# A change to a kernel

A Trainium2 kernel in raw Bass. Each change is traced through the code before it is run; then its result is given, and at the end why.

## The inputs

From the reference program:

~~~python
D_MODEL = 1024
BATCH = 1
SEQ = 512
DEPTH = 2
CTX_LEN = 256
GRID_W = 64
HEAD_DIM = 64
Q_BLOCK = 128
ROPE_BASE = 10000.0
EPS = 1e-6
NEG_INF = -1e30
WIN = 128
A_HEADS = 8
A_KV_HEADS = 2
A_GROUP = A_HEADS // A_KV_HEADS
B_HEADS = 4
B_NOPE = 64
B_ROPE = 32
B_V = 64
B_Q_RANK = 256
B_KV_RANK = 128
C_HEADS = 4
C_DH = 32
C_V = 2 * C_DH
A_WIDTH = A_HEADS * HEAD_DIM
B_WIDTH = B_HEADS * B_V
C_WIDTH = C_HEADS * C_V
MIX_WIDTH = A_WIDTH + B_WIDTH + C_WIDTH
IN_SPLITS = (A_HEADS * HEAD_DIM, A_KV_HEADS * HEAD_DIM, A_KV_HEADS * HEAD_DIM,
             B_Q_RANK, B_KV_RANK, B_ROPE,
             C_HEADS * 2 * C_DH, C_HEADS * 2 * C_DH, C_HEADS * C_V)
IN_WIDTH = sum(IN_SPLITS)
N_EXPERTS = 16
EC_FACTOR = 2
D_EXPERT = 512
kernel_name = "hybrid_parallel_heads_diffusion_block"
_drawn_inputs = setup_inputs
def setup_inputs(seed: int = 0) -> dict:
    key = jax.random.key(seed)
    ks = jax.random.split(key, 25)
    def nrm(k, shape, s):
        return jax.random.normal(k, shape, jnp.float32) * s
    def gain(k, shape):
        return 1.0 + nrm(k, shape, 0.02)
    return {
        "x": nrm(ks[0], (BATCH, SEQ, D_MODEL), 1.0),
        "c": nrm(ks[1], (BATCH, D_MODEL), 1.0),
        "ctx": nrm(ks[2], (BATCH, CTX_LEN, D_MODEL), 1.0),
        "c_ctx": nrm(ks[3], (D_MODEL,), 1.0),
        "norm1": gain(ks[4], (DEPTH, D_MODEL)),
        "norm2": gain(ks[5], (DEPTH, D_MODEL)),
        "w_ada": nrm(ks[6], (DEPTH, D_MODEL, 6 * D_MODEL), 0.5 * D_MODEL ** -0.5),
        "b_ada": nrm(ks[7], (DEPTH, 6 * D_MODEL), 0.02),
        "w_in": nrm(ks[8], (DEPTH, D_MODEL, IN_WIDTH), D_MODEL ** -0.5),
        "sink": nrm(ks[9], (DEPTH, A_HEADS), 0.5),
        "mla_q_norm": gain(ks[10], (DEPTH, B_Q_RANK)),
        "w_uq": nrm(ks[11], (DEPTH, B_Q_RANK, B_HEADS * (B_NOPE + B_ROPE)), B_Q_RANK ** -0.5),
        "mla_kv_norm": gain(ks[12], (DEPTH, B_KV_RANK)),
        "w_ukv": nrm(ks[13], (DEPTH, B_KV_RANK, B_HEADS * (B_NOPE + B_V)), B_KV_RANK ** -0.5),
        "lam_q1": nrm(ks[14], (DEPTH, C_DH), 0.1),
        "lam_k1": nrm(ks[15], (DEPTH, C_DH), 0.1),
        "lam_q2": nrm(ks[16], (DEPTH, C_DH), 0.1),
        "lam_k2": nrm(ks[17], (DEPTH, C_DH), 0.1),
        "diff_norm": gain(ks[18], (DEPTH, C_V)),
        "w_out": nrm(ks[19], (DEPTH, MIX_WIDTH, D_MODEL), MIX_WIDTH ** -0.5),
        "w_router": nrm(ks[20], (DEPTH, D_MODEL, N_EXPERTS), D_MODEL ** -0.5),
        "w_gate": nrm(ks[21], (DEPTH, N_EXPERTS, D_MODEL, D_EXPERT), D_MODEL ** -0.5),
        "w_up": nrm(ks[22], (DEPTH, N_EXPERTS, D_MODEL, D_EXPERT), D_MODEL ** -0.5),
        "w_down": nrm(ks[23], (DEPTH, N_EXPERTS, D_EXPERT, D_MODEL), D_EXPERT ** -0.5),
        "final_norm": gain(ks[24], (D_MODEL,)),
    }
def setup_inputs(seed=0):
    import zlib
    import numpy as np
    out = dict(_drawn_inputs(seed))
    spreads = {}
    factors = {'norm1': 8.0,
     'norm2': 6.01,
     'sink': 8.0,
     'mla_q_norm': 8.0,
     'mla_kv_norm': 8.0,
     'lam_q1': 8.0,
     'lam_k1': 7.033,
     'lam_q2': 5.636,
     'lam_k2': 3.757,
     'diff_norm': 8.0,
     'final_norm': 2.85}
    for name, (base, spread) in spreads.items():
        noise = np.random.default_rng([zlib.crc32(name.encode()), seed]).standard_normal(out[name].shape)
        drawn = base * np.exp(spread * noise) if base else spread * noise
        out[name] = jnp.asarray(drawn.astype(out[name].dtype))
    for name, factor in factors.items():
        out[name] = (out[name] * factor).astype(out[name].dtype)
    return out
~~~

## The kernel

This version passes the check below. Parts that the changes do not touch are left out, as marked.

~~~python
from contextlib import ExitStack
import numpy as np
import concourse.bass as bass
from concourse import mybir
F32 = mybir.dt.float32
U32 = mybir.dt.uint32
ALU = mybir.AluOpType
ACT = mybir.ActivationFunctionType
AX_X = mybir.AxisListType.X
P = 128
D = 1024
KT = D // P
SEQ, CTX = 512, 256
TOK = SEQ + CTX
LT, CT = SEQ // P, CTX // P
NT = LT + CT
# ... lines 17 to 21 left out
A_HEADS, A_KV, HD = 8, 2, 64
B_HEADS, B_NOPE, B_ROPE, B_V, B_QR, B_KVR = 4, 64, 32, 64, 256, 128
B_QK = B_NOPE + B_ROPE
C_HEADS, C_DH, C_V = 4, 32, 64
# ... lines 26 to 29 left out
NE, FE = 16, 512
CAP_L, CAP_C = 2 * SEQ // NE, 2 * CTX // NE
# ... lines 32 to 39 left out
NI = A_HEADS + B_HEADS + C_HEADS
# ... lines 41 to 47 left out
def shape_constants():
# ... lines 49 to 56 left out
    for c0, s0, rot in ((K_CA, K_SA, HD), (K_CB, K_SB, B_ROPE)):
        nf = rot // 4
        inv = (np.float32(ROPE_BASE) ** (-np.arange(nf, dtype=np.float32) / np.float32(nf))).astype(np.float32)
        for t in range(LT):
            tok = t * P + np.arange(P)
            for axis, pos in enumerate((tok // GRID_W, tok % GRID_W)):
# ... lines 63 to 65 left out
                k[:, c0 + o:c0 + o + 2 * nf] = np.concatenate([cos, cos], 1)
# ... lines 67 to 70 left out
def nq(l):
    return NT if l < DEPTH - 1 else LT
def wait_in_loop(eng, regs, known, count, *waits):
    values = []
    for reg, (sem, value) in zip(regs, waits):
        if not isinstance(value, int):
            eng.reg_mov(reg, value)
            value = eng.snap(reg)
        values.append((sem, value))
    eng.wait_ge(known, count)
    for sem, value in values:
        eng.wait_ge(sem, value)
class Steps:
# ... lines 84 to 92 stand in the diff
    elif kind == "A":
        lat = list(range(max(0, qi - 1), min(LT - 1, qi + 1) + 1))
    else:
        lat = list(range(LT))
    c0 = SEQ - P * len(lat)
    return [(t, c0 + P * n) for n, t in enumerate(lat)] + [(LT + c, SEQ + P * c) for c in range(CT)]
def act_share(n):
    return min(4, n - 1)
def keys_only(l, t):
    return l == DEPTH - 1 and t >= LT
def chunk_cols(l, t, ch):
    a, b = IN_CHUNK[ch]
    if keys_only(l, t):
        b = {0: a, 1: CQ, 2: QD, 3: b}[ch]
    return a, b
def small_uses(l, t):
    return [0, 2, 4, 5, 7] if keys_only(l, t) else list(range(8))
MAIN = [(l, t, ch) for l in range(DEPTH) for t in range(NT) for ch in range(NCH)]
SMALL = [(l, t, u) for l in range(DEPTH) for t in range(NT) for u in small_uses(l, t)]
def main_count(l, t, ch):
    return sum(1 for m in MAIN if m <= (l, t, ch) and chunk_cols(*m)[1] > chunk_cols(*m)[0])
def small_count(l, t, u=7):
    return sum(1 for m in SMALL if m <= (l, t, u))
def small_before(l, t, u):
    return max([n + 1 for n, m in enumerate(SMALL) if m < (l, t, u) and m[2] % 2 == u % 2], default=0)
def tile_before(l, t, k=1):
    n = l * NT + t - k
    return n // NT, n % NT
# ... lines 121 to 134 left out
def build(nc, x, c, ctx_in, c_ctx, norm1, norm2, w_ada, b_ada, w_in, sink, q_norm, w_uq, kv_norm, w_ukv,
# ... lines 136 to 140 left out
    def sem(name):
        return es.enter_context(nc.semaphore(name))
    x_s = nc.dram_tensor("x_s", (TOK, D), F32).ap()
    h2_s = nc.dram_tensor("h2_s", (TOK, D), F32).ap()
# ... lines 145 to 147 left out
    store = sb("store", NBLK * TOK + TOK + 2 * 2 * TOK)
    work = sb("work", 7744)
# ... lines 150 to 171 left out
    ps = es.enter_context(nc.psum_tensor("ps", [P, 8, 512], F32))
# ... lines 173 to 180 left out
    qk_t = store[:, 0:NBLK * TOK].rearrange("p (b t) -> p b t", b=NBLK)
    o = NBLK * TOK
    va = store[:, o:o + TOK].rearrange("p (t n) -> p t n", t=NT)
    vb = store[:, o + TOK:o + 3 * TOK].rearrange("p (t n) -> p t n", t=NT)
    vc = store[:, o + 3 * TOK:o + 5 * TOK].rearrange("p (t n) -> p t n", t=NT)
# ... lines 186 to 192 left out
    h_t = [work[:, n * D:(n + 1) * D].rearrange("p (k t) -> p k t", k=KT) for n in range(2)]
    pt = [work[:, 2048 + n * IN_W:2048 + (n + 1) * IN_W] for n in range(2)]
    o = 2048 + 2 * IN_W
    c_t = work[:, o:o + 384].rearrange("p (k t) -> p k t", k=3)
    q96 = work[:, o + 384:o + 768].rearrange("p (h d) -> p h d", h=B_HEADS)
    k96 = work[:, o + 768:o + 1152].rearrange("p (h d) -> p h d", h=B_HEADS)
    rtmp = work[:, o + 1152:o + 1152 + 640]
    pw = TOK + 8
    prob = [work[:, n * pw:(n + 1) * pw] for n in range(3)]
    o = 3 * pw
    prob_t = [work[:, o + n * TOK:o + (n + 1) * TOK].rearrange("p (b t) -> p b t", b=NT) for n in range(4)]
    o += 4 * TOK
    ob = [work[:, o + n * D:o + (n + 1) * D] for n in range(2)]
    ov = [hx[:, n * P:(n + 1) * P] for n in range(2)]
    csq = hx[:, 2 * P:2 * P + 256]
    g1 = work[:, 0:2 * D].rearrange("p (i n) -> p i n", i=2)
    h2_t = work[:, 2 * D:3 * D].rearrange("p (k t) -> p k t", k=KT)
# ... lines 210 to 215 stand in the diff
    tmpo = work[:, 5 * D:5 * D + 512]
    fgain = work[:, 0:D]
    fx = [work[:, (1 + t) * D:(2 + t) * D] for t in range(LT)]
    ss, msq, rstd = st[:, 0:2], st[:, 2:4], st[:, 4:6]
    ss2, ms2, rs2 = st[:, 6:8], st[:, 8:10], st[:, 10:12]
    mx, negm = st[:, 12:14], st[:, 14:34]
    sums, rinv = st[:, 34:54], st[:, 62:78]
    r1, cc = st[:, 78:82], st[:, 82:86]
    css, cms, crs = st[:, 94:98], st[:, 98:102], st[:, 102:106]
    fss, fms, frs = st[:, 110:114], st[:, 114:118], st[:, 118:122]
    rmx, rsum, rrec = st[:, 106:107], st[:, 107:108], st[:, 108:109]
    c_in, consts_in, cols_in, sink_in = sem("c_in"), sem("consts_in"), sem("cols_in"), sem("sink_in")
    ring_in = [sem(f"ring_in{n}") for n in range(NSLOT)]
    qz_in, spare_in = sem("qz_in"), sem("spare_in")
    mod_init, mod_stored = sem("mod_init"), sem("mod_stored")
    modc_in, wproj_in = sem("modc_in"), sem("wproj_in")
    g1_in, g2_in = sem("g1_in"), sem("g2_in")
    x_first = sem("x_first")
    x_in = [sem(f"x_in{n}") for n in range(2)]
    xo_in = [sem(f"xo_in{n}") for n in range(2)]
    xg_in = [sem(f"xg_in{n}") for n in range(2)]
    fgain_in, fx_in = sem("fgain_in"), [sem(f"fx_in{t}") for t in range(LT)]
    fss_done, fms_done, frs_done = sem("fss_done"), sem("fms_done"), sem("frs_done")
    xs_stored, h2_stored, scattered, out_stored = (
        sem("xs_stored"), sem("h2_stored"), sem("scattered"), sem("out_stored"))
    pool_did, act_did, dve_did = sem("pool_did"), sem("act_did"), sem("dve_did")
    zeroed, csil_e, csil_done, first_cols = sem("zeroed"), sem("csil_e"), sem("csil_done"), sem("first_cols")
    lam_e, lam_p = sem("lam_e"), sem("lam_p")
    ada_mm, ada_row, ada_sum, ada_out = sem("ada_mm"), sem("ada_row"), sem("ada_sum"), sem("ada_out")
    modc_done = sem("modc_done")
    sumsq, ms_done, rstd_done, xhat, t1_mm, h_done = (
        sem("sumsq"), sem("ms_done"), sem("rstd_done"), sem("xhat"), sem("t1_mm"), sem("h_done"))
    main_mm, main_ev, sq2, ms2_done, rs2_done, cqn = (
        sem("main_mm"), sem("main_ev"), sem("sq2"), sem("ms2_done"), sem("rs2_done"), sem("cqn"))
    small_mm, small_ev, rope_ac, rope_b = sem("small_mm"), sem("small_ev"), sem("rope_ac"), sem("rope_b")
    sink_done, qz_done, s_mm, neg_done, exp_done, comb = (
        sem("sink_done"), sem("qz_done"), sem("s_mm"), sem("neg_done"), sem("exp_done"), sem("comb"))
    t_mm, pta_ev, ptd_ev = sem("t_mm"), sem("pta_ev"), sem("ptd_ev")
    pv_mm, ov_ev, back_mm, o_ev = sem("pv_mm"), sem("ov_ev"), sem("back_mm"), sem("o_ev")
    cms_done, crs_done, on_done, ot_mm, ota_ev, otd_ev = (
        sem("cms_done"), sem("crs_done"), sem("on_done"), sem("ot_mm"), sem("ota_ev"), sem("otd_ev"))
    wo_mm, xo_done, lg_mm, rmax_done, rexp_done, aff_done, at_mm, at_ev = (
        sem("wo_mm"), sem("xo_done"), sem("lg_mm"), sem("rmax_done"), sem("rexp_done"), sem("aff_done"),
        sem("at_mm"), sem("at_ev"))
    top_done, gt_mm, gv_done, gi_done = sem("top_done"), sem("gt_mm"), sem("gv_done"), sem("gi_done")
    xgt_mm, xgt_ev, gate_mm, silu_done, up_mm, hid_done = (
        sem("xgt_mm"), sem("xgt_ev"), sem("gate_mm"), sem("silu_done"), sem("up_mm"), sem("hid_done"))
    hidt_mm, hidt_ev, down_mm, y_done, out_done = (
        sem("hidt_mm"), sem("hidt_ev"), sem("down_mm"), sem("y_done"), sem("out_done"))
# ... lines 265 to 268 left out
    def wait_slot(eng, item):
        r = place[item]
        eng.wait_ge(ring_in[r % NSLOT], 16 * (r // NSLOT + 1))
    def tile_no(l, t):
        return l * NT + t
    def step_no(l, qi, j):
        return (l * NT + qi) * NS + j
    def item_no(l, qi, i):
        return (l * NT + qi) * NI + i
    def pair_no(l, qi, i):
        return item_no(l, qi, i) // 2
    def pair_behind(l, qi, i, k):
        n = qi * NI // 2 + i // 2 - k
        return (n // (NI // 2), n % (NI // 2) * 2) if n >= 0 else None
    def wait_x(eng, g):
        if g:
            eng.wait_ge(x_in[g % 2], 16 * (g // 2 + g % 2))
        else:
            eng.wait_ge(x_first, 16)
# ... lines 288 to 306 left out
    with nc.Block() as block:
        @block.sync
        def _(sp):
# ... lines 310 to 318 left out
            def freed(item):
# ... lines 320 to 322 left out
                elif kind == "in":
                    sp.wait_ge(main_mm, main_count(l, NT - 1, n))
                elif kind == "out":
                    sp.wait_ge(wo_mm, 2 * tile_no(l, nq(l) - 1) + n + 1)
# ... lines 327 to 332 left out
            def load(r):
# ... lines 334 to 338 left out
                else:
                    src, width = source(plan[r])
                    dst = slot(r)[:, 0:KT * width].rearrange("p (k n) -> p k n", k=KT)
                    sp.dma_start(dst, src).then_inc(ring_in[r % NSLOT], 16)
# ... lines 343 to 359 left out
            for l in range(DEPTH - 1):
# ... lines 361 to 364 left out
                with sp.Fori(0, (NE - LOOP_E) // BODY) as it:
                    for b in range(BODY):
                        e = BODY * it + (LOOP_E + b)
                        for n, (kind, src, back, seen) in enumerate((
# ... lines 369 to 372 left out
                            sp.wait_ge(back, e + (l * NE + seen))
                            w = {"d": w_down, "g": w_gate, "u": w_up}[kind][l, bass.ds(e + src, 1)]
# ... lines 375 to 381 left out
            for n, (kind, half_, dst, landed, _, _) in enumerate(PAIR_SLOTS):
                if kind == "u":
                    sp.wait_ge(pv_mm, pair_no(DEPTH - 1, LT - 1, NI - 1) + 1)
                else:
                    freed(plan[R - NSLOT + (n if kind == "g" else n - 2)])
                sp.dma_start(dst, expert_weights(kind, DEPTH - 1, half_)).then_inc(landed, 16)
            with sp.Fori(0, PAIRS - 1) as it:
                for n, (kind, half_, dst, landed, _, read) in enumerate(PAIR_SLOTS):
# ... lines 390 to 394 left out
                    sp.dma_start(dst, w.rearrange("e (p k) n -> (e p) (k n)", k=k)).then_inc(landed, 16)
            sp.wait_ge(gt_mm, DEPTH)
            sp.dma_start(fgain, final_norm.partition_broadcast(P)).then_inc(fgain_in, 16)
            sp.wait_ge(scattered, 16 * NE * DEPTH)
            for t in range(LT):
                sp.dma_start(fx[t], x_s[t * P:(t + 1) * P, :]).then_inc(fx_in[t], 16)
            for t in range(LT):
                sp.wait_ge(out_done, t + 1)
                sp.dma_start(out[0, t * P:(t + 1) * P, :], fx[t]).then_inc(out_stored, 16)
            sp.wait_ge(out_stored, 16 * LT)
        @block.gpsimd
        def _(pool):
            own = Steps(pool, pool_did)
            counts = [pool.alloc_register(f"pool_count{n}") for n in range(2)]
            def power(dst, src, n):
                return pool.tensor_tensor(dst, src, half[:, 0:n], ALU.pow)
            pool.memset(half[:], -0.5).then_inc(zeroed, 1)
            pool.memset(csil[:], 0.0).then_inc(zeroed, 1)
            pool.memset(qz[:], 0.0).then_inc(zeroed, 1)
            col = "(p k) -> p k"
            def projection_weights(l):
                with nc.allow_non_contiguous_dma(reason="a few columns"):
                    pool.dma_start(wuq[:].rearrange("p (k n) -> p k n", k=2),
                                   w_uq[l].rearrange("(p k) n -> p k n", k=2)).then_inc(wproj_in, 16)
                    pool.dma_start(wukv[:], w_ukv[l]).then_inc(wproj_in, 16)
                    pool.dma_start(gcol[:, 0:2], q_norm[l].rearrange(col, k=2)).then_inc(wproj_in, 16)
                    pool.dma_start(gcol[:, 2:3], kv_norm[l].rearrange(col, k=1)).then_inc(wproj_in, 16)
                    pool.dma_start(dgain[:], diff_norm[l].partition_broadcast(P)).then_inc(wproj_in, 16)
                    for n, v in enumerate((lam_q1, lam_k1, lam_q2, lam_k2)):
                        pool.dma_start(lamb[:, n * C_DH:(n + 1) * C_DH],
                                       v[l].partition_broadcast(P)).then_inc(wproj_in, 16)
# ... lines 426 to 431 left out
            def modulation_columns(l, part):
                for n in range(2):
                    for i in range(2):
                        m = 3 * part + n
                        pool.dma_start(modc[:, ((2 * part + n) * 2 + i) * KT:((2 * part + n) * 2 + i + 1) * KT],
                                       mod_s[l, i, m * D:(m + 1) * D].rearrange(col, k=KT)).then_inc(modc_in, 16)
            def load_x(l, t):
                pool.dma_start(xt[:, (t % 2) * D:(t % 2 + 1) * D], tile_rows(l, t)).then_inc(x_in[t % 2], 16)
# ... lines 440 to 446 left out
            def norm_power(n):
                pool.wait_ge(ms_done, n + 1)
                power(rstd[:, n % 2:n % 2 + 1], msq[:, n % 2:n % 2 + 1], 1).then_inc(rstd_done, 1)
            def tile_rows(l, t):
                if l:
                    return x_s[t * P:(t + 1) * P, :]
                return x[0, t * P:(t + 1) * P, :] if t < LT else ctx_in[0, (t - LT) * P:(t - LT + 1) * P, :]
            norms = 0
            for l in range(DEPTH):
                if l == 0:
                    norm_power(0)
# ... lines 458 to 485 stand in the diff
                        pool.wait_ge(s_mm, step_no(pl, pq, NS - 1) + 1)
                    z = qz[:, (g % 2) * 16 * P:(g % 2 + 1) * 16 * P].rearrange("p (h t) -> p h t", h=16)
                    cols = slice(qi * P, (qi + 1) * P)
                    for k in range(2):
                        own.did(pool.tensor_copy(z[64 * k:64 * k + 64, 4 * k:4 * k + 4, :],
                                                 qk_t[64 * k:64 * k + 64, B_AQ:B_AQ + 4, cols]))
                    for r in range(4):
                        last = pool.tensor_copy(z[32 * r:32 * r + 32, 8 + r:16:4, :],
                                                qk_t[32 * r:32 * r + 32, B_CQ:B_CQ + 2, cols])
# ... lines 495 to 504 stand in the diff
                        if n is not None:
                            store_modulation(n)
                    pool.wait_ge(cms_done, g + 1)
                    power(crs, cms, 4).then_inc(crs_done, 1)
                pool.wait_ge(mod_stored, 16 * (len(ada_items) - ADA_FIRST))
                modulation_columns(l, 1)
                pool.wait_ge(otd_ev, len([a for a in ATT if a[0] <= l]))
                pool.wait_ge(ota_ev, len([a for a in ATT if a[0] <= l]))
                for i in range(2):
# ... lines 514 to 516 left out
                for t in range(nq(l) + 1):
                    g = tile_no(l, t)
                    if t < nq(l):
                        pool.wait_ge(xhat, norms + max(0, t - 1))
# ... lines 521 to 523 left out
                    if t >= 1:
                        g = tile_no(l, t - 1)
# ... lines 526 to 528 left out
                        norm_power(norms + t - 1)
                        pool.wait_ge(xhat, norms + t)
                        pool.dma_start(h2_s[(t - 1) * P:t * P, :], hx[:]).then_inc(h2_stored, 16)
                norms += nq(l)
                pool.wait_ge(wo_mm, 2 * tile_no(l, nq(l) - 1) + 2)
                pool.dma_start(g2[0:CAP_L, :], mod_s[l, 0, 5 * D:6 * D].partition_broadcast(CAP_L)).then_inc(g2_in, 16)
                more, i = (CAP_C, 1) if nq(l) > LT else (CAP_L, 0)
                pool.dma_start(g2[CAP_L:CAP_L + more, :],
                               mod_s[l, i, 5 * D:6 * D].partition_broadcast(more)).then_inc(g2_in, 16)
                pool.wait_ge(h2_stored, 16 * (tile_no(l, nq(l) - 1) + 1))
                pool.wait_ge(xs_stored, 16 * (tile_no(l, nq(l) - 1) + 1))
                pool.wait_ge(gi_done, l + 1)
                rows = CAP_L + (CAP_C if nq(l) > LT else 0)
                def step(e, n, bidx, first):
                    if bidx < NE:
                        if not (l == 0 and first and bidx < 2):
                            pool.wait_ge(xgt_mm, n - 1)
                        if not (l == 0 and first and bidx < 4):
                            pool.wait_ge(scattered, (n - 3) * 16)
                        ic = ix[0:rows, bidx % 4:bidx % 4 + 1]
                        ins = pool.tensor_copy(ic, gidx[0:rows, bass.ds(e, 1)])
                        ins.then_inc(pool_did, 1)
                        own.n += 1
                        wait_in_loop(pool, counts, gi_done, l + 1, (pool_did, own.base + own.n))
# ... lines 553 to 555 left out
                    if not first or bidx >= 3:
                        before = [] if l == 0 and first and bidx == 3 else [(scattered, (n - 3) * 16)]
                        wait_in_loop(pool, counts, gi_done, l + 1, (y_done, n - 2), *before)
                        pool.indirect_dma_start(
                            out=x_s[:, :],
                            out_offset=bass.IndirectOffsetOnAxis(
                                ap=ix[0:rows, (bidx - 3) % 4:(bidx - 3) % 4 + 1], axis=0),
                            in_=y[(bidx - 3) % 2][0:rows, :], in_offset=None, compute_op=ALU.add
                        ).then_inc(scattered, 16)
                if l == DEPTH - 1:
# ... lines 566 to 571 stand in the diff
                    for b in range(BODY):
                        e = BODY * it + (LOOP_E + b)
                        step(e, e + l * NE, LOOP_E + b, False)
                own.base, own.n = 0, start + NE - LOOP_E
                for e in range(NE, NE + 3):
                    step(e, l * NE + e, e, False)
            def gather(p):
                ic = ix[:, 2 * p:2 * p + 1]
                pool.tensor_copy(ic, gidx[:, p:p + 1])
                own.did(pool.tensor_copy(ix[0:CAP_L, 2 * p + 1:2 * p + 2], gidx[0:CAP_L, PAIRS + p:PAIRS + p + 1]))
# ... lines 582 to 585 left out
            def scatter(p):
                for h in range(2):
                    pool.wait_ge(y_done, PAIR_BASE + p + 1)
                    pool.wait_ge(scattered, 16 * (PAIR_BASE + 2 * p + h))
# ... lines 590 to 593 left out
                    ).then_inc(scattered, 16)
# ... lines 595 to 600 left out
            for t in range(LT):
                pool.wait_ge(fms_done, t + 1)
                power(frs[:, t:t + 1], fms[:, t:t + 1], 1).then_inc(frs_done, 1)
        @block.scalar
        def _(act):
# ... lines 606 to 617 left out
            norms = 0
            for l in range(DEPTH):
                def square(t):
                    wait_x(act, tile_no(l, t))
                    if norms + t >= 2:
                        act.wait_ge(ms_done, norms + t - 1)
                    if norms + t >= 1:
                        act.wait_ge(xhat, norms + t)
                        act.wait_ge(t1_mm, norms + t)
                    if l and t == 0:
                        act.wait_ge(h2_stored, 16 * tile_no(0, NT))
                    act.activation(hx[:], xt[:, (t % 2) * D:(t % 2 + 1) * D], ACT.Square,
                                   accum_out=ss[:, (norms + t) % 2:(norms + t) % 2 + 1]).then_inc(sumsq, 1)
                def main_evacuate(t, ch):
                    n = tile_no(l, t)
                    p = pt[n % 2]
                    if ch == 0 and n >= 2:
                        act.wait_ge(small_mm, small_count(*tile_before(l, t, 2)))
# ... lines 636 to 640 left out
                    if l and t == 0 and ch == 1:
                        act.wait_ge(down_mm, l * NE)
                        act.wait_ge(scattered, 16 * NE * l)
                    src = ps[:, ch, :]
                    if ch == 0:
                        last = act.copy(p[:, QA:KA].rearrange("p (h k d) -> p k h d", k=2, d=HD),
                                        src.rearrange("p (k h d) -> p k h d", k=2, d=HD))
                    elif ch == 1:
                        act.copy(p[:, KA:VA], src[:, 0:VA - 512])
                        last = act.copy(va[:, t, :], src[:, VA - 512:CQ - 512])
                        if not keys_only(l, t):
                            last = act.copy(p[:, CQ:CKV], src[:, CQ - 512:512])
                    elif ch == 2:
                        b = chunk_cols(l, t, ch)[1]
                        last = act.copy(p[:, CKV:b], src[:, 0:b - CKV])
                    else:
                        act.copy(p[:, KD:VD], src[:, 0:VD - KD])
                        last = act.copy(vc[:, t, :], src[:, VD - KD:512])
                    last.then_inc(main_ev, 1)
                def squares2(t):
                    n = tile_no(l, t)
                    p = pt[n % 2]
                    act.wait_ge(main_ev, main_count(l, t, 3))
                    if n >= 1:
                        act.wait_ge(ms2_done, n)
                        act.wait_ge(sq2, n)
                    last = act.activation(ps[:, 3, 256:384], p[:, CKV:KR], ACT.Square, accum_out=ss2[:, 1:2])
                    if not keys_only(l, t):
                        last = act.activation(ps[:, 3, 0:256], p[:, CQ:CKV], ACT.Square, accum_out=ss2[:, 0:1])
                    last.then_inc(sq2, 1)
                def small_evacuate(t, u):
                    if u not in small_uses(l, t):
                        return
                    n = tile_no(l, t)
                    act.wait_ge(small_mm, small_count(l, t, u))
                    src = ps[:, 6 + u % 2, :]
                    cols = slice(t * P, (t + 1) * P)
                    if u == 0:
                        if t == 0:
                            act.wait_ge(wproj_in, 16 * 9 * (l + 1))
                        if n >= 1:
                            act.wait_ge(small_mm, small_count(*tile_before(l, t), 2))
                        for k in range(2 if keys_only(l, t) else 0, 3):
                            last = act.activation(c_t[:, k, :], src[:, k * P:(k + 1) * P], ACT.Identity,
                                                  scale=gcol[:, k:k + 1])
                    elif u == 1:
                        if n >= 1:
                            act.wait_ge(small_mm, small_count(*tile_before(l, t)))
                        last = act.copy(q96, src[:, 0:384].rearrange("p (h d) -> p h d", h=B_HEADS))
                    elif u == 2:
                        if keys_only(l, t):
                            act.wait_ge(small_mm, small_count(*tile_before(l, t)))
                        kv = src.rearrange("p (h d) -> p h d", h=B_HEADS)
                        act.copy(k96[:, :, 0:B_NOPE], kv[:, :, 0:B_NOPE])
                        last = act.copy(vb[:, t, :].rearrange("p (h d) -> p h d", h=B_HEADS), kv[:, :, B_NOPE:])
                    else:
                        b0, nb, rows = [(0, 4, P), (4, 4, P), (8, 1, P), (9, 4, B_QK), (13, 4, B_QK)][u - 3]
                        gap = 3 if u == 4 and keys_only(l, t) else 1
                        last = act.copy(qk_t[0:rows, b0:b0 + nb:gap, cols],
                                        src[0:rows, 0:nb * P].rearrange("p (b t) -> p b t", b=nb)[:, ::gap, :])
                    last.then_inc(small_ev, 1)
                square(0)
                lambda_exps(l)
                for t in range(NT + 1):
                    if t + 1 < NT:
                        square(t + 1)
                    for ch in range(NCH):
                        if t < NT:
# ... lines 709 to 718 left out
                        if t < NT and ch == 3:
                            squares2(t)
                norms += NT
                def softmax(s):
# ... lines 723 to 726 left out
                    c0, c1 = kt[0][1], TOK + (kind == "A")
# ... lines 728 to 755 left out
                for k, s in enumerate(seq):
                    _, qi, j = s
# ... lines 758 to 779 left out
                def square_o(t):
                    n = norms + t
                    act.wait_ge(xo_done, tile_no(l, t) + 1)
                    act.wait_ge(ms_done, n - 1)
                    act.wait_ge(t1_mm, n)
                    if t:
                        act.wait_ge(h2_stored, 16 * tile_no(l, t))
                    act.activation(hx[:], xt[:, (t % 2) * D:(t % 2 + 1) * D], ACT.Square,
                                   accum_out=ss[:, n % 2:n % 2 + 1]).then_inc(sumsq, 1)
                def router_exp(t):
                    act.wait_ge(rmax_done, tile_no(l, t) + 1)
                    act.activation(aff_e, ps[:, 6, 0:NE], ACT.Exp, bias=rmx, accum_out=rsum).then_inc(rexp_done, 1)
                def affinity_store(t):
                    g = tile_no(l, t)
                    act.wait_ge(at_mm, g + 1)
                    act.copy(rtop[0:NE, t * P:(t + 1) * P], ps[0:NE, 7, 0:P]).then_inc(at_ev, 1)
# ... lines 796 to 846 left out
        def _(dve):
# ... lines 848 to 851 left out
            dve.wait_ge(zeroed, 2)
# ... lines 853 to 913 left out
            norms = 0
            for l in range(DEPTH):
                def prepare(t):
# ... lines 917 to 920 left out
                    if l and t == 0:
                        dve.wait_ge(h2_stored, 16 * tile_no(0, NT))
                    normalise(n, t % 2, hx[:]).then_inc(xhat, 1)
                def modulated(t):
                    n = tile_no(l, t)
                    dve.wait_ge(t1_mm, norms + t + 1)
# ... lines 927 to 932 left out
                def finish_b(t):
                    n = tile_no(l, t)
                    p = pt[n % 2]
                    dve.wait_ge(small_ev, small_count(l, t, 2))
                    if t < LT:
# ... lines 938 to 946 left out
                        own.did(dve.tensor_tensor(qr, qr, cos.unsqueeze(1).to_broadcast([P, B_HEADS, 32]), ALU.mult))
                        own.did(dve.tensor_tensor(
# ... lines 949 to 951 left out
                def finish_main(t):
                    n = tile_no(l, t)
                    p = pt[n % 2]
                    dve.wait_ge(sq2, n + 1)
                    if n >= 1:
                        dve.wait_ge(rs2_done, n)
                    if not keys_only(l, t):
                        dve.tensor_scalar(ms2[:, 0:1], ss2[:, 0:1], 1.0 / B_QR, EPS, ALU.mult, ALU.add)
                    dve.tensor_scalar(ms2[:, 1:2], ss2[:, 1:2], 1.0 / B_KVR, EPS, ALU.mult, ALU.add
                                      ).then_inc(ms2_done, 1)
                    dve.wait_ge(rs2_done, n + 1)
                    if not keys_only(l, t):
                        dve.tensor_scalar(p[:, CQ:CKV], p[:, CQ:CKV], rs2[:, 0:1], None, ALU.mult)
                    dve.tensor_scalar(p[:, CKV:KR], p[:, CKV:KR], rs2[:, 1:2], None, ALU.mult).then_inc(cqn, 1)
                    if t < LT:
                        own.did(rope(p[:, QA:VA], A_HEADS + A_KV, 16, kc[:, K_CA + t * 64:K_CA + t * 64 + 64],
                                     kc[:, K_SA + t * 64:K_SA + t * 64 + 64]))
                    dve.wait_ge(main_ev, main_count(l, t, 3))
                    if t < LT:
# ... lines 971 to 993 left out
                for t in range(NT + 1):
                    if t + 1 < NT:
# ... lines 996 to 998 left out
                    if t + 1 < NT:
                        modulated(t + 1)
                    if t < NT:
                        finish_main(t)
                norms += NT
                def row_max(s):
                    _, qi, j = s
# ... lines 1006 to 1008 left out
                    c0, c1 = kt[0][1], TOK + (kind == "A")
# ... lines 1010 to 1012 left out
                    if kind == "A" and qi < LT:
                        if 0 < qi < LT - 1:
                            v = sc[:, 0:512].rearrange("p (b t) -> p b t", b=4)[:, 1:4:2, :]
                            mk = kc[:, K_MASK:K_MASK + 2 * P].rearrange("p (b t) -> p b t", b=2)
                        elif qi:
                            v, mk = sc[:, c0:c0 + P], kc[:, K_MASK:K_MASK + P]
                        else:
                            v, mk = sc[:, SEQ - P:SEQ], kc[:, K_MASK + P:K_MASK + 2 * P]
                        own.did(dve.tensor_tensor(v, v, mk, ALU.add))
                    own.did(dve.tensor_reduce(mx[:, n % 2:n % 2 + 1], sc[:, c0:c1], AX_X, ALU.max))
# ... lines 1023 to 1025 left out
                def finish_pair(pair):
# ... lines 1027 to 1030 left out
                    n = pair_no(l, qi, i)
                    j = ITEM.index(i)
                    src = sums[:, j:j + 2] if i < 12 else sums[:, j:j + 3:2]
                    own.did(dve.reciprocal(rinv[:, i:i + 2], src))
# ... lines 1035 to 1037 left out
                    dve.tensor_tensor(ob[g % 2][:, i * 64:(i + 2) * 64].rearrange("p (h d) -> p h d", h=2),
                                      ps[:, 6, P:2 * P].rearrange("p (h d) -> p h d", h=2),
                                      rinv[:, i:i + 2].unsqueeze(2).to_broadcast([P, 2, 64]), ALU.mult
                                      ).then_inc(o_ev, 1)
                    if i == NI - 2:
                        norm_c(qi)
                def norm_c(qi):
                    g = ATT.index((l, qi))
                    dve.wait_ge(o_ev, pair_no(l, qi, NI - 1) + 1)
                    oc = ob[g % 2][:, 768:1024].rearrange("p (h d) -> p h d", h=C_HEADS)
                    cq3 = csq.rearrange("p (h d) -> p h d", h=C_HEADS)
                    own.did(dve.tensor_tensor(cq3, oc, oc, ALU.mult))
                    own.did(dve.tensor_reduce(css, cq3, AX_X, ALU.add))
                    dve.tensor_scalar(cms, css, 1.0 / C_V, EPS, ALU.mult, ALU.add).then_inc(cms_done, 1)
                    own.did(dve.tensor_tensor(oc, oc, dgain[:].unsqueeze(1).to_broadcast([P, C_HEADS, C_V]),
# ... lines 1053 to 1065 left out
                for k, s in enumerate(seq):
                    _, qi, j = s
# ... lines 1068 to 1070 left out
                    if kind == "C" and m == 0:
                        dve.wait_ge(exp_done, n + 2)
                        own.did(dve.reciprocal(r1[:, h:h + 1], sums[:, j + 1:j + 2]))
                        own.did(dve.scalar_tensor_tensor(out=cc[:, h:h + 1], in0=sums[:, j:j + 1], scalar=r1[:, h:h + 1],
                                                         in1=neg_lam, op0=ALU.mult, op1=ALU.mult))
                        c0 = key_tiles(l, qi, kind)[0][1]
                        dve.scalar_tensor_tensor(out=prob[n % 3][:, c0:TOK], in0=prob[(n + 1) % 3][:, c0:TOK],
                                                 scalar=cc[:, h:h + 1], in1=prob[n % 3][:, c0:TOK],
# ... lines 1079 to 1088 left out
                                        bank(5)[:, 0:(nb - a) * P].rearrange("p (b t) -> p b t", b=nb - a)
                                        ).then_inc(ptd_ev, 1)
                        if ITEM[j] % 2:
                            finish_pair(pair_behind(l, qi, ITEM[j], 1))
                        if qi and ITEM[j] == OT_AFTER:
                            output_half(qi - 1)
                    a = ada_at(l, qi, j)
                    if a is not None:
                        ada_copy(a)
                finish_pair((nq(l) - 1, NI - 2))
# ... lines 1099 to 1105 stand in the diff
                    x2 = xt[:, (t % 2) * D:(t % 2 + 1) * D]
                    for h in range(2):
                        dve.wait_ge(wo_mm, 2 * g + h + 1)
                        own.did(dve.tensor_tensor(tmpo, ps[:, 2 * (g % 2) + h, :],
                                                  g1[:, int(t >= LT), h * 512:(h + 1) * 512], ALU.mult))
                        last = dve.tensor_tensor(x2[:, h * 512:(h + 1) * 512], x2[:, h * 512:(h + 1) * 512], tmpo,
# ... lines 1112 to 1117 stand in the diff
                    mean_square(n)
                    normalise(n, t % 2, hx[:]).then_inc(xhat, 1)
                def modulated_rows(t):
                    g = tile_no(l, t)
                    dve.wait_ge(t1_mm, norms + t + 1)
                    if t:
                        dve.wait_ge(lg_mm, g)
                    modulate(h2_t, bank(4, 2).rearrange("p (k t) -> p k t", k=KT), 1, int(t >= LT),
                             P).then_inc(h_done, 1)
                def router_softmax(t):
                    g = tile_no(l, t)
                    dve.wait_ge(lg_mm, g + 1)
                    own.did(dve.tensor_reduce(rmx, ps[:, 6, 0:NE], AX_X, ALU.max))
                    dve.tensor_scalar(rmx, rmx, -1.0, None, ALU.mult).then_inc(rmax_done, 1)
                    dve.wait_ge(rexp_done, g + 1)
                    own.did(dve.reciprocal(rrec, rsum))
                    if t:
                        dve.wait_ge(at_mm, g)
# ... lines 1136 to 1166 stand in the diff
                    last = dve.tensor_scalar(sidx_f[0:NE, CAP_L:rows], sidx_f[0:NE, CAP_L:rows], float(SEQ), None,
                                             ALU.add)
                if l == DEPTH - 1:
                    dve.tensor_copy(sval[0:NE, CAP_L:P], sval[0:NE, 0:CAP_L])
                    last = dve.tensor_copy(sidx_f[0:NE, CAP_L:P], sidx[0:NE, 0:CAP_L])
                last.then_inc(top_done, 1)
                dve.wait_ge(gt_mm, l + 1)
                if l:
                    dve.wait_ge(scattered, 16 * NE)
# ... lines 1176 to 1184 left out
                def step(n, e, b, first):
                    if b < NE:
# ... lines 1187 to 1189 left out
                        for i, (r0, r1_) in enumerate([(0, CAP_L), (CAP_L, rows)][:1 + (rows > CAP_L)]):
                            src = ps[:, 0:2, 0:4 * rows].rearrange("p b (k t) -> p b k t", k=4)[:, :, :, r0:r1_]
                            dst = xg_t[b % 2].rearrange("p (b k) t -> p b k t", b=2)[:, :, :, r0:r1_]
                            w = r1_ - r0
                            for bb in range(2):
                                a_ = mc[:, 3, i, 4 * bb:4 * bb + 4].unsqueeze(2).to_broadcast([P, 4, w])
                                own.did(dve.tensor_tensor(dst[:, bb], src[:, bb], a_, ALU.mult))
# ... lines 1197 to 1199 left out
                            if i == 0 and rows > CAP_L:
                                own.did(last)
                        last.then_inc(xgt_ev, 1)
                    if not first or b >= 2:
                        dve.wait_ge(down_mm, n - 1)
                        if not (l == 0 and first and b < 4):
                            dve.wait_ge(scattered, (n - 3) * 16)
# ... lines 1207 to 1220 left out
                with dve.Fori(0, (NE - LOOP_E) // BODY) as it:
                    own.base = it * (per * BODY)
# ... lines 1223 to 1225 left out
                own.base = 0
# ... lines 1227 to 1230 left out
            with dve.Fori(0, PAIRS // 2) as it:
                own.base = 4 * it
                for b in range(2):
# ... lines 1234 to 1236 left out
                    for bb in range(2):
                        a_ = mc[:, 3, 0, 4 * bb:4 * bb + 4].unsqueeze(2).to_broadcast([P, 4, P])
                        own.did(dve.tensor_tensor(xg_t[b][:, 4 * bb:4 * bb + 4, :],
# ... lines 1240 to 1247 left out
                    dve.wait_ge(scattered, 16 * (2 * (2 * it + b) + (PAIR_BASE - 2)))
                    dve.scalar_tensor_tensor(out=y[b], in0=bank(5, 2), scalar=gval[:, bass.ds(2 * it + b, 1)],
                                             in1=g2, op0=ALU.mult, op1=ALU.mult).then_inc(y_done, 1)
            own.base, own.n = 0, start + 2 * PAIRS
# ... lines 1252 to 1257 left out
            for t in range(LT):
                if t + 1 < LT:
# ... lines 1260 to 1264 left out
        def _(pe):
# ... lines 1266 to 1279 left out
            def ada_columns(n):
# ... lines 1281 to 1283 left out
                rows = slice(64 * (n % 2), 64 * (n % 2) + 64)
# ... lines 1285 to 1294 left out
            norms = 0
            for l in range(DEPTH):
                def transpose_x(t):
                    n = norms + t
                    pe.wait_ge(xhat, n + 1)
# ... lines 1300 to 1304 left out
                def main(t, ch):
                    n = tile_no(l, t)
                    w = weights(("in", l, ch), IN_CHUNK[ch][1] - IN_CHUNK[ch][0])
                    a, b = chunk_cols(l, t, ch)
                    if ch == 0:
                        pe.wait_ge(h_done, norms + t + 1)
# ... lines 1311 to 1324 left out
                def small(t, u):
# ... lines 1326 to 1329 left out
                    if small_before(l, t, u):
                        pe.wait_ge(small_ev, small_before(l, t, u))
                    dst = ps[:, 6 + u % 2, :]
# ... lines 1333 to 1339 left out
                    elif u == 1:
                        pe.wait_ge(small_ev, small_count(l, t, 0))
# ... lines 1342 to 1346 left out
                    elif u == 2:
                        pe.wait_ge(small_ev, small_count(l, t, 0))
# ... lines 1349 to 1386 left out
                def scores(s):
                    _, qi, j = s
# ... lines 1389 to 1391 left out
                    if j == 0:
                        pe.wait_ge(qz_done, g + 1)
# ... lines 1394 to 1405 left out
                    dst = bank(2 * (n % 2), 2)
# ... lines 1407 to 1419 left out
                pe.wait_ge(main_ev, main_count(l, NT - 1, 3))
                pe.wait_ge(sq2, tile_no(l, NT - 1) + 1)
                pe.wait_ge(small_ev, small_count(l, NT - 1))
                scores(seq[0])
                scores(seq[1])
                def transpose_prob(s):
                    _, qi, j = s
# ... lines 1427 to 1429 left out
                    if kind == "C":
                        pe.wait_ge(comb, C_HEADS * (l * NT + qi) + h + 1)
                        src = prob[(n - 1) % 3]
                    else:
                        pe.wait_ge(exp_done, n + 1)
                        src = prob[n % 3]
# ... lines 1436 to 1444 left out
                def values(pair):
# ... lines 1446 to 1453 left out
                    if it:
                        pe.wait_ge(o_ev, it // 2)
# ... lines 1456 to 1465 left out
                def back(pair):
# ... lines 1467 to 1480 left out
                for k, s in enumerate(seq):
                    _, qi, j = s
# ... lines 1483 to 1502 left out
                def logits(t):
                    g = tile_no(l, t)
                    pe.wait_ge(h_done, norms + t + 1)
# ... lines 1506 to 1513 left out
                def affinities(t):
                    g = tile_no(l, t)
                    pe.wait_ge(aff_done, g + 1)
                    if t:
                        pe.wait_ge(at_ev, g)
# ... lines 1519 to 1522 left out
                pe.wait_ge(o_ev, pair_no(l, nq(l) - 1, NI - 1) + 1)
# ... lines 1524 to 1616 left out
            with pe.Fori(0, PAIRS // 2) as it:
                for b in range(2):
# ... lines 1619 to 1630 left out
                    for g, (bk, read, done) in enumerate(((2, silu_done, gate_mm), (3, hid_done, up_mm))):
                        pe.wait_ge(read, n)
                        for w, landed, count in pair_w[2 * g:2 * g + 2]:
                            pe.wait_ge(landed, count)
# ... lines 1635 to 1638 left out
                        last.then_inc(done, 1)
# ... lines 1640 to 1645 left out
                    for w, landed, count in pair_w[4:6]:
                        pe.wait_ge(landed, count)
# ... lines 1648 to 1670 left out
~~~

## The check

Each version is built for the chip and then run in the instruction-level simulator with its race detector on. The run must end, and the outputs must be finite and agree with the reference within bounds. A version can fail by a data race, a semaphore race, a deadlock, NaN or inf, wrong values, a read of memory that it has not written, or a refusal by the build. The simulator fills memory that was never written with NaN and refuses most reads of bytes that still belong to an earlier tile. The race detector takes semaphore waits and drains, with what follows from them, as order. Queue order serves between TensorE's matmuls and transposes, except in the row-tile case below; on another engine it does not order a compute instruction's write after an earlier compute instruction's read, whatever the distance. It also counts as data races, when nothing orders them, two engines on one PSUM bank and 32-partition quadrant, reads included; two matmuls from different row tiles of one tiling mode into one bank and quadrant; and two Pool instructions in which different Q7 cores both read or both write the same 16 partitions, the cores being counted from each operand's start partition. A wait on an engine's compute instruction covers its earlier compute instructions. Most reads of SBUF or PSUM bytes last written under another tensor's name are refused, padding included.

## Change 1, to the kernel above

~~~diff
--- before.py
+++ after.py
@@ -84,9 +84,13 @@
     def __init__(self, eng, sem):
         self.eng, self.sem, self.base, self.n = eng, sem, 0, 0
     def did(self, ins):
+        self.count(ins)
+        self.wait()
+    def count(self, ins):
         ins.then_inc(self.sem, 1)
         self.n += 1
-        self.eng.wait_ge(self.sem, self.base + self.n)
+    def wait(self, back=0):
+        self.eng.wait_ge(self.sem, self.base + self.n - back)
 def key_tiles(l, qi, kind):
     if qi >= LT:
         lat = []
@@ -210,6 +214,7 @@
     aff = work[:, 3 * D:3 * D + NE]
     aff_e = work[:, 3 * D + 32:3 * D + 32 + NE]
     rtop = work[:, 3 * D + 64:3 * D + 64 + TOK]
+    rtop2 = work[:, 5 * D + 512:5 * D + 512 + TOK]
     sval = work[:, 4 * D:4 * D + P]
     sidx_f = work[:, 4 * D + P:4 * D + 2 * P]
     sidx = work[:, 4 * D + 2 * P:4 * D + 3 * P].bitcast(U32)
@@ -458,28 +463,8 @@
                     load_x(0, 1)
                     projection_weights(0)
                     later_inputs()
-                else:
-                    pool.wait_ge(o_ev, pair_no(0, NT - 1, NI - 1) + 1)
-                    projection_weights(l)
-                    modulation_columns(l, 0)
-                for t in range(NT + 1):
-                    if t < NT:
-                        if l and t == 0:
-                            pool.wait_ge(scattered, 16 * NE)
-                        if norms + t >= 2:
-                            pool.wait_ge(xhat, norms + t - 1)
-                            load_x(l, t)
-                        if norms + t:
-                            norm_power(norms + t)
-                    if t >= 1:
-                        n = tile_no(l, t - 1)
-                        pool.wait_ge(ms2_done, n + 1)
-                        a = int(keys_only(l, t - 1))
-                        power(rs2[:, a:2], ms2[:, a:2], 2 - a).then_inc(rs2_done, 1)
-                norms += NT
-                pool.wait_ge(zeroed, 3)
-                pool.wait_ge(small_ev, small_count(l, NT - 1))
                 def pad_queries(qi):
+                    pool.wait_ge(small_ev, small_count(l, qi))
                     g = ATT.index((l, qi))
                     if g >= 2:
                         pl, pq = ATT[g - 2]
@@ -495,10 +480,29 @@
                         if r < 3:
                             own.did(last)
                     last.then_inc(qz_done, 1)
-                pad_queries(0)
+                    pool.wait_ge(qz_done, g + 1)
+                if l == 0:
+                    pool.wait_ge(zeroed, 3)
+                for t in range(NT + 1):
+                    if t < NT:
+                        if l and t == 0:
+                            pool.wait_ge(scattered, 16 * NE)
+                        if norms + t >= 2:
+                            pool.wait_ge(xhat, norms + t - 1)
+                            load_x(l, t)
+                        if norms + t:
+                            norm_power(norms + t)
+                    if t >= 1:
+                        n = tile_no(l, t - 1)
+                        pool.wait_ge(ms2_done, n + 1)
+                        a = int(keys_only(l, t - 1))
+                        power(rs2[:, a:2], ms2[:, a:2], 2 - a).then_inc(rs2_done, 1)
+                    if t in (3, 4):
+                        pad_queries(t - 3)
+                norms += NT
                 for qi in range(nq(l)):
                     g = ATT.index((l, qi))
-                    if qi + 1 < nq(l):
+                    if 2 <= qi + 1 < nq(l):
                         pad_queries(qi + 1)
                     for j in range(NS):
                         n = ada_sum_at(l, qi, j)
@@ -566,6 +570,8 @@
                     break
                 for e in range(LOOP_E):
                     step(e, l * NE + e, e, True)
+                projection_weights(l + 1)
+                modulation_columns(l + 1, 0)
                 start = own.n
                 with pool.Fori(0, (NE - LOOP_E) // BODY) as it:
                     own.base = it * BODY
@@ -1099,7 +1105,7 @@
                 output_half(nq(l) - 1)
                 modulation(l, 1)
                 dve.wait_ge(g1_in, 16 * 3 * (l + 1))
-                def residual(t):
+                def residual(t, extra):
                     g = tile_no(l, t)
                     n = norms + t
                     dve.wait_ge(xo_in[t % 2], 16 * (g // 2 + 1))
@@ -1112,6 +1118,7 @@
                                                  ALU.add)
                         if h == 0:
                             own.did(last)
+                            top_rounds(extra)
                         else:
                             last.then_inc(xo_done, 1)
                             dve.wait_ge(xo_done, g + 1)
@@ -1136,31 +1143,33 @@
                     dve.tensor_scalar(aff, aff_e, rrec, None, ALU.mult).then_inc(aff_done, 1)
                 rows = CAP_L + (CAP_C if nq(l) > LT else 0)
                 sets = [(0, SEQ, 0, CAP_L)] + ([(SEQ, TOK, CAP_L, CAP_C)] if nq(l) > LT else [])
-                rounds = [(a, b, c0 + 8 * r, r == cap // 8 - 1) for a, b, c0, cap in sets for r in range(cap // 8)]
-                early = 3 if nq(l) > LT else 0
-                def top_round(a, b, c0, done):
-                    o8 = slice(c0, c0 + 8)
-                    own.did(dve.max(sval[0:NE, o8], rtop[0:NE, a:b]))
-                    own.did(dve.max_index(sidx[0:NE, o8], sval[0:NE, o8], rtop[0:NE, a:b]))
-                    if not done:
-                        own.did(dve.match_replace(rtop[0:NE, a:b], sval[0:NE, o8], rtop[0:NE, a:b], -1.0))
+                rounds = [(a, b, c0, r, r == cap // 8 - 1) for a, b, c0, cap in sets for r in range(cap // 8)]
+                def top_rounds(n):
+                    for _ in range(min(n, len(rounds))):
+                        a, b, c0, r, done = rounds.pop(0)
+                        if r == 0:
+                            dve.wait_ge(at_ev, tile_no(l, b // P - 1) + 1)
+                        o8 = slice(c0 + 8 * r, c0 + 8 * r + 8)
+                        src, dst = (rtop, rtop2) if r % 2 == 0 else (rtop2, rtop)
+                        own.did(dve.max(sval[0:NE, o8], src[0:NE, a:b]))
+                        if not done:
+                            own.count(dve.match_replace(dst[0:NE, a:b], sval[0:NE, o8], src[0:NE, a:b], -1.0))
+                        own.count(dve.max_index(sidx[0:NE, o8], sval[0:NE, o8], src[0:NE, a:b]))
+                        own.wait(0 if done else 1)
+                beside = nq(l) > LT
                 for t in range(nq(l)):
-                    if early and t == NT - 1:
-                        dve.wait_ge(at_ev, tile_no(l, LT - 1) + 1)
-                        for r in rounds[:early]:
-                            top_round(*r)
-                    residual(t)
+                    last_tile = beside and t == NT - 1
+                    residual(t, 3 if last_tile else 0)
                     if t:
                         router_softmax(t - 1)
+                    if last_tile:
+                        top_rounds(1)
                     modulated_rows(t)
+                if beside:
+                    top_rounds(2)
                 router_softmax(nq(l) - 1)
                 norms += nq(l)
-                if not early:
-                    dve.wait_ge(at_ev, tile_no(l, LT - 1) + 1)
-                for r in rounds[early:]:
-                    if r[0] == SEQ:
-                        dve.wait_ge(at_ev, tile_no(l, nq(l) - 1) + 1)
-                    top_round(*r)
+                top_rounds(len(rounds))
                 last = dve.tensor_copy(sidx_f[0:NE, 0:CAP_L], sidx[0:NE, 0:CAP_L])
                 if nq(l) > LT:
                     own.did(dve.tensor_copy(sidx_f[0:NE, CAP_L:rows], sidx[0:NE, CAP_L:rows]))
~~~

### Trace

1. Diff, in order.
 - `Steps.did` is split into `count` and `wait(back)`.
 - `rtop2` is new: `work` columns 5632..6400.
 - Pool's layer head loses the `o_ev` wait, `projection_weights(l)`, `modulation_columns(l, 0)` and the wait on `small_ev` for all tiles.
 - `pad_queries` gains `small_ev, small_count(l, qi)` in front and `qz_done, g + 1` behind. It runs for qi 0 and 1 at t = 3 and 4, and in the attention loop from qi 2.
 - `zeroed` 3 is awaited only in layer 0.
 - The layer l+1 weight and column loads move between the first LOOP_E expert steps and the Pool `Fori`.
 - DVE `residual` takes `extra`. Top-k rounds alternate `rtop` and `rtop2`, `match_replace` precedes `max_index`, and rounds are spread over the last tile.

2. `Steps`. `did` still waits base + n. In loops base is an expression, and `- back` subtracts an int from it; `n - 1` on a loop expression already stands in `pool.wait_ge(xgt_mm, n - 1)`. Each round still counts 3 (2 when done), so later `start` values agree.

3. `rtop2` placement. `tmpo` is 5120..5632, `sval`/`sidx_f`/`sidx` 4096..4480, `rtop` 3136..3904: no overlap. End 6400 is below 7744. Older owners: `ob[0]` is 5400..6424 (3·776 + 4·768 = 5400); pt[1], c_t and q96 belong to the projection phase. Can PE still read `ob[0]`? Layer 0's last `ob[0]` user is g = 4. The first `rtop2` write follows `dve.wait_ge(wo_mm, 2 * g + h + 1)` = 11 at t = 5. PE completes in order, so the output transposes precede it. In layer 1 all rounds follow the tile loop. Layer 1's pt[1] evacuation by ACT comes after `scattered, 16 * NE * l` at t = 0, behind top-k. The definition of `g2` is left out; the printed `work` views of the expert phase do not reach 5632.

4. One round by hand, r = 0: `max` reads rtop[0:512] and is waited. `match_replace` writes rtop2[0:512] from rtop (n = 2). `max_index` reads rtop and sval and writes sidx (n = 3). `own.wait(1)` waits for 2. Does round 1 read a finished rtop2? Its `max` follows the wait that covers `match_replace`. Does round 1's `match_replace` into rtop overtake round 0's `max_index`, which reads rtop? Between them stands `own.did(dve.max(...))`, waiting for 4, which includes `max_index`. That closes the write-after-read.

5. Can the wait for n − 1 be met by the wrong increment? Both increments come from DVE compute instructions, and the Trainium skill's architecture page for PSUM says the VectorE queue is strict FIFO; under the check, a wait on an engine's compute instruction covers its earlier compute instructions. `max_index` therefore cannot supply the count ahead of `match_replace`.

6. Values: `max_index` searches the unreplaced source, as before. Odd rounds read rtop2 and write rtop over the same a:b. Round 7 (src rtop2) is done, has no replace, and waits fully. The context set restarts at r = 0 with rtop[512:768], which ACT wrote. rtop2[512:768] is filled by its own first replace before it is read. Nothing unwritten is read.

7. Round counts: layer 0 has 8 + 4 = 12. Three run in `residual(5, 3)`, one after softmax(4), two after modulated rows, six at the end. The first waits `at_ev` ≥ tile_no(0, 3) + 1 = 4; the context set waits 6. Layer 1: 8 rounds, waiting 10. ACT's stores for tile 4 touch rtop columns 512..640, outside the latent range.

8. Deadlock question for `at_ev` 4 inside residual(5): the old code waited for it ahead of residual(5), so it cannot depend on anything residual(5) produces. Softmax(3) is issued by DVE at t = 4. tmpo's reuse for h = 1 is guarded by `own.did(last)`, which stays ahead of the rounds.

9. Pool t = 3, layer 0: power for tile 2 has run after `ms2_done` 3. ACT evacuates main tiles with small tiles one behind (loop to NT + 1), so tile 0's small results are due in pass 1, before squares2(2). `small_ev` ≥ 8 needs no later Pool work. At t = 4, tile 1 needs 16, due in pass 2. Layer 1 tiles 0 and 1 are full, not keys-only. No cycle appears.

10. Are query blocks final then? Rope is applied to `p` before the small transposes; `qk_t` is written by ACT, and use 7 is the tile's last. ACT's small evacuations of the layer's later tiles use other columns. PE itself waits `small_ev, small_count(l, NT - 1)` before `scores`, so the removed Pool wait is not needed for keys.

11. Pool cores: power on 128 partitions precedes a copy starting at partition 0, with matching cores. The next copy, starting at 64, follows `own.did`. The last copy starts at 96, where core numbering shifts; the next `norm_power` would have different cores there. `pool.wait_ge(qz_done, g + 1)` separates them.

12. qz reuse: layer 1 g = 6 and 7 wait for `s_mm` of ATT[4] and [5]. Zeros come from `zeroed` 3, awaited on Pool before the first copy. The attention loop skips qi 1, already padded, and `qz_done` reaches g + 1 once each.

13. Early weight loads: readers of wuq and wukv (PE), gcol (ACT), dgain and lamb (DVE). Pool has passed `wo_mm` 12, `ota_ev` and `gi_done` 1; top-k and hence norm_c precede gi_done through top_done and gt_mm. So the lost `o_ev` wait is covered. `wproj_in` layer-0 waits at 144 are past, and layer 1 wants 288. Pool's `break` skips this in the last layer, so l + 1 = 1 only.

14. `modulation_columns(1, 0)` reads mod_s[1]. Layer 0's `mod_stored` wait for `len(ada_items) - ADA_FIRST` precedes it. It writes modc columns 0..32, while part 1 uses 32..64. `modc_in` keeps its order (0,1), (1,0), (1,1).

15. Weighing: no certain fault remains. The riskiest new access is `match_replace` into `rtop` while the previous `max_index` may still read it; the wait inside `own.did(dve.max(...))` closes it. Remaining doubt lies in buffers whose definitions are left out, chiefly a possible alias of `rtop2`. The forecast is a pass.

Verdict before the run: it passes the check (chance of passing: 82 in 100).

### Result

The version passed the check.

## Why change 1 passed

A near version failed with a data race:

~~~text
RaceCondition: Serialization hazard (Pool instruction with Q7 core 0 reading SBUF partitions 96-111 then Pool instruction with Q7 core 6 reading SBUF partitions 96-111): the earlier instruction is Pool instruction #38 and engine Pool is only synchronized with Pool instructions through #37 when the current instruction issues; two Q7 cores both reading, or both writing, the same 16 SBUF partitions at the same time can corrupt data and hang the Pool engine (seen on trn2 hardware). Make the Pool engine wait for the earlier instruction's completion before it issues the current one.
Earlier instruction:
[cut]
~~~

From that version to this one:

~~~diff
--- before.py
+++ after.py
@@ -481,4 +481,5 @@
                             own.did(last)
                     last.then_inc(qz_done, 1)
+                    pool.wait_ge(qz_done, g + 1)
                 if l == 0:
                     pool.wait_ge(zeroed, 3)
~~~

The fragile place is the end of `pad_queries`, now called inside the tile loop at t = 3 and 4. Its fourth small copy starts at partition 96. `if r < 3:` puts `own.did(last)` only on the first three, so the fourth carries just `last.then_inc(qz_done, 1)`. At t = 3 the next Pool compute instruction is `norm_power(norms + 4)`, a `power` over operands that start at partition 0. Its `ms_done` wait does not follow from `qz_done`.

Cores count from the operand's start partition, so core 0 of the copy and core 6 of the power both read partitions 96-111. Without the line, the message reports that pair of cores and partitions, with Pool synchronised only through #37. That fits #38 as the r = 3 copy after the waited r = 2 copy. The likely second instruction is the `norm_power`; the message does not name it.

`pool.wait_ge(qz_done, g + 1)` makes Pool wait for that copy before issuing more. The rule against two cores reading the same 16 partitions comes from the message.

In the original, `pad_queries(0)` was followed by `pad_queries(1)`, whose first copy starts at 0, spans 64 partitions and is waited. The later `power(crs, cms, 4)` waits on `cms_done`, likely downstream of the padded queries' use; that chain is partly left out.

The trace in hindsight. The forecast was right. Step 11 decided it: it found the copy that "starts at 96, where core numbering shifts", and named the wait on `qz_done` that separates it from `norm_power`. The near version shows that the line is needed. Step 15 ranked a different access, `match_replace` into `rtop`, as riskiest; its closing wait is real and the passing run reported no race there. Step 9 rested on left-out ACT lines for when tile 0's small results appear, and step 3 left a possible alias of `rtop2` open; the pass leaves both without a fault in the simulator. On a chip: not run.

To carry over. When Pool instructions move next to new neighbours, check the start partition of each operand, and check that the last instruction of a moved group is waited for on Pool before one that splits the same partitions among different Q7 cores.
